# A change to a kernel

A Trainium2 kernel in raw Bass. Each change is traced through the code before it is run; then its result is given, and at the end why.

## The inputs

From the reference program:

~~~python
D_MODEL = 1024
BATCH = 1
SEQ = 1024
DEPTH = 1
RET_HEADS = 4
RET_DK = 128
RET_DV = 256
RET_CHUNK = 128
SWA_HEADS = 8
SWA_KV_HEADS = 2
SWA_DH = 64
WINDOW = 128
D_FF = 4 * D_MODEL
EPS = 1e-6
RET_QK = RET_HEADS * RET_DK
RET_V = RET_HEADS * RET_DV
SWA_Q = SWA_HEADS * SWA_DH
SWA_KV = SWA_KV_HEADS * SWA_DH
IN_SPLITS = (RET_QK, RET_QK, RET_V, RET_V, SWA_Q, SWA_KV, SWA_KV, D_MODEL, D_MODEL)
D_IN = sum(IN_SPLITS)
SPLIT_IDX = tuple(int(i) for i in np.cumsum(IN_SPLITS)[:-1])
MIX_WIDTH = D_MODEL
POOL_WIDTH = MIX_WIDTH // 2
POOL_WINDOWS = (2, 4, 8, 16)
N_POOL_GROUPS = len(POOL_WINDOWS)
POOL_GROUP_WIDTH = POOL_WIDTH // N_POOL_GROUPS
ATTN_WIDTH = MIX_WIDTH - POOL_WIDTH
HEAD_DIM = 64
N_HEADS = ATTN_WIDTH // HEAD_DIM
IN_WIDTH = POOL_WIDTH + 3 * ATTN_WIDTH + N_HEADS
D_FF_2 = 4 * D_MODEL
BLOCK_Q = 128
LN_EPS = 1e-5
NEG_INF = -1e30
ALPHA = float((2.0 * DEPTH) ** 0.25)
BETA = float((8.0 * DEPTH) ** -0.25)
_drawn_inputs = setup_inputs
def setup_inputs(seed=0):
    out = dict(first_inputs(seed))
    for name, value in second_inputs(seed + 1).items():
        if name != "x":
            out[name + "_2"] = value
    return out
def setup_inputs(seed=0):
    import zlib
    import numpy as np
    out = dict(_drawn_inputs(seed))
    spreads = {}
    factors = {'post_mix_norm': 3.557,
     'pre_mlp_norm': 4.133,
     'post_mlp_norm': 4.521,
     'b_f_2': 4.328,
     'pool_scale_2': 3.191,
     'ln2_b_2': 2.667}
    for name, (base, spread) in spreads.items():
        noise = np.random.default_rng([zlib.crc32(name.encode()), seed]).standard_normal(out[name].shape)
        drawn = base * np.exp(spread * noise) if base else spread * noise
        out[name] = __import__('jax').numpy.asarray(drawn.astype(out[name].dtype))
    for name, factor in factors.items():
        out[name] = (out[name] * factor).astype(out[name].dtype)
    return out
~~~

## The kernel

This version passes the check below. Parts that the changes do not touch are left out, as marked.

~~~python
from contextlib import ExitStack
import numpy as np
import concourse.bass as bass
from concourse import mybir
F32 = mybir.dt.float32
F32R = mybir.dt.float32r
BF16 = mybir.dt.bfloat16
ACT = mybir.ActivationFunctionType
ALU = mybir.AluOpType
T = 1024
D = 1024
NT = 8
ALPHA = float(2.0 ** 0.25)
EPS = 1e-6
LN_EPS = 1e-5
NEG = -1e30
# ... lines 17 to 23 stand in the diff
    c[:, 0:128] = np.eye(128)
    c[:, 128:256] = np.where(i[None, :] > i[:, None], NEG, 0.0)
    for h in range(4):
        lg = np.log(1.0 - 2.0 ** (-5.0 - h))
        diff = i[None, :] - i[:, None]
        c[:, 256 + 128 * h:384 + 128 * h] = np.where(diff >= 0, np.exp(lg * np.maximum(diff, 0)), 0.0) * 128 ** -0.5
        c[:, 768 + 128 * h:896 + 128 * h] = np.exp(lg * (i + 1.0))[None, :]
# ... lines 31 to 36 stand in the diff
        b[:, h, :] = np.where((dist >= 0) & (dist < 128), -(2.0 ** -(h + 1.0)) * dist, NEG)
    return c.astype(np.float32), b.reshape(128, 2048).astype(np.float32)
class Engine:
    def __init__(self, sem, e):
        self.sem, self.e, self.count, self.seen = sem, e, 0, {}
    def wait(self, *tokens):
        for t in tokens:
            if t is None:
                continue
            sem, value = t
            if self.seen.get(id(sem), 0) >= value:
                continue
            self.seen[id(sem)] = value
            if self.e is not None:
                self.e.wait_ge(sem, value)
    def do(self, f, *tokens):
        self.wait(*tokens)
        self.count += 1
        if self.e is not None:
            f(self.e).then_inc(self.sem, 1)
        return (self.sem, self.count)
    def run(self, f):
        if self.e is not None:
            f(self.e)
    def now(self):
# ... lines 62 to 71 stand in the diff
class Pipeline:
    def __init__(self, n, *stages):
        self.n, self.stages, self.step = n, stages, 0
    def push(self, *_):
        for lag in reversed(range(len(self.stages))):
            t = self.step - lag
            if 0 <= t < self.n:
                self.stages[lag](t)
        self.step += 1
        if self.step == self.n:
            for _ in range(len(self.stages) - 1):
                self.push()
def interleave(main, side, ratio):
    live = [main, side]
    credit = 0.0
    while live:
        if main in live:
            credit += 1.0
            try:
                next(main)
            except StopIteration:
                live.remove(main)
        else:
            credit += 1e9
        while side in live and credit >= ratio:
            credit -= ratio
            try:
                next(side)
            except StopIteration:
                live.remove(side)
            if main not in live:
                credit = 1e9
def build(nc, wp, x_in, rows, small, cst, swab, poolw, wf, out, sg, cd, yd):
    args = (wp, x_in, rows, small, cst, swab, poolw, wf, out, sg, cd, yd)
    with ExitStack() as ctx:
# ... lines 107 to 109 left out
        for reg, name in ((block.sync, "sp"), (block.scalar, "act"), (block.vector, "dve"), (block.gpsimd, "pool"),
                          (block.tensor, "pe")):
            @reg
            def _(e, name=name):
                said.append(program(nc, ctx, bank_t, made, sems, name, e, *args))
    assert all(d == said[0] for d in said)
    return said[0]
def program(nc, ctx, bank_t, made, sems, turn, engine, wp, x_in, rows, small, cst, swab, poolw, wf, out, sg, cd, yd):
    base = (nc.sbuf_base + 31) // 32 * 32
    def at(name, kb, shape, dt=F32):
        if name not in made:
            made[name] = nc.alloc_sbuf_tensor_at(name, shape, dt, offset=base + int(kb * 1024))
        return made[name]
# ... lines 123 to 126 left out
    banks = Banks(bank_t)
    pe, act, dve, pool, sp = (Engine(sem(f"s_{n}"), engine if n == turn else None) for n in ("pe", "act", "dve", "pool", "sp"))
    descs = []
    mark = {}
    XO, WO, RO, HO, CO, FO = 0, 32, 72, 84, 148, 149.625
    X = at("X", XO, [128, NT, D])
    whi = [at(f"whi{i}", WO + 4 * i, [128, 1024], F32R) for i in range(SLOTS)]
    wlo = [at(f"wlo{i}", WO + 20 + 4 * i, [128, 1024], F32R) for i in range(SLOTS)]
    raw = [at(f"raw{i}", RO + 4 * i, [128, 1024]) for i in range(RAWS)]
    ident = at("ident", CO, [128, 128])
    identb = at("identb", CO + 0.5, [128, 128], BF16)
    maskb = at("maskb", CO + 0.75, [128, 128], BF16)
    st = at("st", CO + 1, [128, 160])
    def H(name):
        return at(name + "hi", HO, [128, NT, T], F32R), at(name + "lo", HO + 32, [128, NT, T], F32R)
    def dma(dst, src, s, value, *tokens):
        sp.wait(*tokens)
        sp.run(lambda e: e.dma_start(dst, src).then_inc(s, 16))
        return (s, value)
    loads = {}
    def load(name, dst, src, *tokens):
        s = loads.setdefault(name, [sem("l_" + name), 0])
        s[1] += 16
# ... lines 150 to 160 stand in the diff
        a = act.do(lambda e: e.activation(whi[s][:, :], r[:, :], ACT.Copy), fetched[n], slot_free.get(n - SLOTS))
        b = dve.do(lambda e: e.tensor_tensor(out=wlo[s][:, :], in0=r[:, :], in1=whi[s][:, :].bitcast(F32),
                                             op=ALU.subtract), a)
        split_tok[n] = (a, b)
        fetch(n + RAWS)
    def ahead(limit):
        while W["split"] < min(limit, NPIECES):
            split(W["split"])
            W["split"] += 1
    def piece(*desc):
        n = W["cur"]
        W["cur"] += 1
        descs.append(desc)
        ahead(n + 1)
        pe.wait(*split_tok[n])
        return n
    def done(n, token):
        slot_free[n] = token
        ahead(n + SLOTS + 1)
    def hl(n):
        return whi[n % SLOTS], wlo[n % SLOTS]
    def mm3(out, sh, sl, mh, ml, first, last):
        pe.run(lambda e: e.matmul(out, sh, mh, start=first, stop=False))
        pe.run(lambda e: e.matmul(out, sh, ml, start=False, stop=False))
        f = lambda e: e.matmul(out, sl, mh, start=False, stop=last)
        if last:
            return pe.do(f)
        pe.run(f)
    def half_product(n, half, hi, lo, evac, *ready):
        wh, wl = hl(n)
        b, P, free = banks.take()
        pe.wait(free, *ready)
        for k in range(8):
            tok = mm3(P[:, :], wh[:, 128 * k:128 * k + 128], wl[:, 128 * k:128 * k + 128],
                      hi[:, k, 512 * half:512 * half + 512], lo[:, k, 512 * half:512 * half + 512], k == 0, k == 7)
            if k == 3:
                yield
        banks.give(b, evac(half, P, tok))
        if half == 1:
            done(n, tok)
        yield
    def feature_major(name, col, hi, lo, evac):
        n = piece("F", name, col)
        for half in range(2):
            yield from half_product(n, half, hi, lo, evac)
    def feature_major_start(name, cols, hi, lo, evacs, ready):
        ns = []
        for half in range(2):
            for c, evac in zip(cols, evacs):
                if half == 0:
                    ns.append(piece("F", name, c))
                run(half_product(ns[cols.index(c)], half, hi, lo, evac, *ready[4 * half + 3]))
    def token_major(name, col, hi, lo, evac):
        ns = [piece("T", name, col, 0), piece("T", name, col, 4)]
        for t in range(NT):
            b, P, free = banks.take()
            pe.wait(free)
# ... lines 218 to 222 left out
            banks.give(b, evac(t, P, tok))
            if t % 4 == 3:
# ... lines 225 to 227 left out
                yield
    def rows_group(name, ks, stat, acc, first, after=None, seed=None):
        mark["pre"] = pe.now()
        ns = [piece("D", name, k) for k in ks]
        for t in range(NT):
            for c in range(2):
                b, P, free = banks.take()
                pe.wait(free)
                for j, k in enumerate(ks):
# ... lines 237 to 241 left out
                if seed is not None:
                    add, ok = seed(t)
                    a = dve.do(lambda e: e.tensor_tensor(out=dst, in0=P[:, :], in1=add[:, 512 * c:512 * c + 512], op=ALU.add),
                               tok, ok, *first)
                elif first:
                    a = act.do(lambda e, dst=dst, P=P: e.activation(dst, P[:, :], ACT.Copy), tok)
                else:
                    a = dve.do(lambda e, dst=dst, P=P: e.tensor_tensor(out=dst, in0=P[:, :], in1=dst, op=ALU.add),
                               tok, act.now() if c == 0 and t == 0 else None, dve.now())
                banks.give(b, a)
# ... lines 252 to 256 left out
            if t % 2:
                yield
    def run(gen):
        for _ in gen:
            pass
    def transpose_split(src, t, hi, lo, tokens, free=()):
        for q in range(2):
            b, P, f = banks.take()
            pe.wait(f, *tokens)
            for j in range(4):
                k = 4 * q + j
                g = lambda e, j=j, k=k, P=P: e.transpose(P[:, 128 * j:128 * j + 128], src[:, 128 * k:128 * k + 128], ident[:, :])
# ... lines 269 to 329 left out
    for q in range(2):
        b, P, f = banks.take()
        pe.wait(f, vs_in)
# ... lines 333 to 358 left out
    def swa_scores(n):
        p = pt_[n % 2]
        j0 = 128 if n == 0 else 0
        last = None
        for mm in range(2):
            pair = [banks.take(), banks.take()]
            for m in range(2 * mm, 2 * mm + 2):
                for g in range(2):
                    b, P, f = pair[g]
                    pe.wait(f, qs_ok)
# ... lines 369 to 371 left out
            for g in range(2):
                b, P, f = pair[g]
                for m in range(2 * mm, 2 * mm + 2):
                    h = 4 * g + m
                    last = dve.do(lambda e: e.tensor_tensor_reduce(
# ... lines 377 to 380 left out
        nm = dve.do(lambda e: e.tensor_scalar(st[:, 32:40], st[:, 24:32], -1.0, None, ALU.mult), last, act.now())
        sk = dve.do(lambda e: e.tensor_tensor(out=st[:, 40:48], in0=st[:, 16:24], in1=st[:, 24:32], op=ALU.subtract), last)
        swa_nm[0] = sk
        for h in range(8):
            ex = act.do(lambda e, h=h: e.activation(p[:, h, j0:256], p[:, h, j0:256], ACT.Exp, bias=st[:, 32 + h:33 + h],
                                                    accum_out=st[:, 48 + h:49 + h]), nm, swa_nm[1])
# ... lines 387 to 395 left out
    def swa_values(n, ready):
        p = pt_[n % 2]
        jts = [1] if n == 0 else [0, 1]
        ob, O, of = banks.take()
        for g in range(2):
            for jt_ in jts:
                b, P, f = banks.take()
                pe.wait(f, ready)
# ... lines 404 to 410 left out
                pe.wait(a, of, vs_ok)
# ... lines 412 to 417 left out
    def swa_all():
        ready = swa_scores(0)
        yield
        for n in range(8):
            nxt = swa_scores(n + 1) if n < 7 else None
            yield
            swa_values(n, ready)
            ready = nxt
# ... lines 426 to 462 left out
    def retention(h):
# ... lines 464 to 470 left out
        for n in range(8):
            c = slice(128 * n, 128 * n + 128)
            b, P, f = banks.take()
            pe.wait(f, rready[h])
# ... lines 475 to 488 left out
            pe.wait(f, s1)
            o = pe.do(lambda e, P=P: e.matmul(P[:, 0:256], ss[n % 2][:, :], rv[i][:, n, :], start=True, stop=n == 0))
            if n > 0:
                pe.wait(q1, s_ok)
                o = pe.do(lambda e, P=P: e.matmul(P[:, 0:256], qtmp[n % 2][:, :], rs[(n - 1) % 2][:, :], start=False, stop=True))
            if n < 7:
                b2, P2, f2 = banks.take()
                pe.wait(f2, k1)
# ... lines 497 to 515 left out
        for m in range(2):
            for q in range(2):
                b, P, f = banks.take()
                pe.wait(f, d)
# ... lines 520 to 565 left out
    for m2 in range(4):
        n = piece("S", "w_swa_out", m2)
        wh, wl = hl(n)
        for mm in range(2):
            m = 2 * m2 + mm
            for half in range(2):
                c = slice(512 * half, 512 * half + 512)
                b, P, f = banks.take()
                pe.wait(f)
                for k in range(4):
                    pe.wait(sw_ok[k])
# ... lines 577 to 588 left out
    for m in range(8):
        n = piece("F", "w_ret_out", m)
        wh, wl = hl(n)
        for half in range(2):
            c = slice(512 * half, 512 * half + 512)
            b, P, f = banks.take()
            pe.wait(f)
            for k in range(8):
                pe.wait(rt_ok[k])
# ... lines 598 to 603 left out
            hi_ = mp[m // 2][:, m % 2, c]
# ... lines 605 to 611 left out
    acc = at("accX", XO, [128, NT, D])
# ... lines 613 to 617 left out
    row_ok = load("row", g1[:, :], rows[1].partition_broadcast(128), swa_dead, ret_dead, pool.now(), dve.now())
    row_ok = load("row", g2[:, :], rows[2].partition_broadcast(128))
    xs_free = [(pool.now(), dve.now())] * 3
    xl = {}
    def fetch_x(t):
        if t < NT:
            xl[t] = load(f"xl{t % 3}", xs[t % 3][:, :], x_in[128 * t:128 * t + 128, :], *xs_free[t % 3])
# ... lines 625 to 629 left out
    def m_square(t):
        r1[t] = act.do(lambda e: e.activation(hj[:, :], acc[:, t, :], ACT.Square, accum_out=st[:, 4 * t:4 * t + 1]),
                       accd[t], mg.get("j"), *z_dead)
        mg["j"] = r1[t]
    def m_residual(t):
        r = rstd(st[:, 4 * t:4 * t + 1], st[:, 4 * t + 1:4 * t + 2], 1.0 / D, EPS, r1[t])
        d = dve.do(lambda e: e.scalar_tensor_tensor(acc[:, t, :], acc[:, t, :], st[:, 4 * t + 1:4 * t + 2], g1[:, :],
                                                    ALU.mult, ALU.mult), r, row_ok)
        r1[t] = pool.do(lambda e: e.tensor_tensor(out=acc[:, t, :], in0=acc[:, t, :], in1=xs[t % 3][:, :], op=ALU.add), d, xl[t])
        xs_free[t % 3] = (r1[t],)
        fetch_x(t + 3)
    def m_square2(t):
        r2[t] = act.do(lambda e: e.activation(hj[:, :], acc[:, t, :], ACT.Square, accum_out=st[:, 4 * t + 2:4 * t + 3]), r1[t], mg["j"])
        mg["j"] = r2[t]
    def m_scale(t):
        r = rstd(st[:, 4 * t + 2:4 * t + 3], st[:, 4 * t + 3:4 * t + 4], 1.0 / D, EPS, r2[t])
        r2[t] = dve.do(lambda e: e.scalar_tensor_tensor(hs[t % 2][:, :], acc[:, t, :], st[:, 4 * t + 3:4 * t + 4], g2[:, :],
                                                        ALU.mult, ALU.mult), r, hs_free[t % 2])
    def m_transpose(t):
        hs_free[t % 2], h2_ok[t] = transpose_split(hs[t % 2], t, hhi2, hlo2, (r2[t],), (mg["x"],))
    mix = Pipeline(NT, m_square, m_residual, m_square2, m_scale, m_transpose)
# ... lines 651 to 653 left out
    for g in range(4):
        if g == 3:
            mg["x"] = pe.now()
        run(rows_group("w_out", [2 * g, 2 * g + 1], lambda k: (mp[k // 2][:, k % 2, :], mlo[:, k, :]), acc, g == 0,
                       mix_after if g == 3 else None))
    def mlp(up, down, hi, lo, ready, acc, first_copy, after, free, tag):
# ... lines 660 to 665 left out
        def up_evac(G, m):
            def evac(half, P, tok):
                i = count[0] % 2
                count[0] += 1
                c = slice(512 * half, 512 * half + 512)
                a = act.do(lambda e: e.activation(rr[i][:, :], P[:, :], ACT.Relu), tok, lastd[i], *free)
                p = pool.do(lambda e: e.tensor_tensor(out=uu[i][:, :], in0=rr[i][:, :], in1=rr[i][:, :], op=ALU.mult), a, lastd[i])
                b = act.do(lambda e: e.activation(uh[G % 2][:, m, c], rr[i][:, :], ACT.Square), a, u_free.get(G - 2))
                lastd[i] = dve.do(lambda e: e.tensor_tensor(out=ul[G % 2][:, m, c], in0=uu[i][:, :],
                                                            in1=uh[G % 2][:, m, c].bitcast(F32), op=ALU.subtract), p, b)
                return a
            return evac
        def up_group(G):
            for m in range(2):
                yield from feature_major(up, 2 * G + m, hi, lo, up_evac(G, m))
            u_ok[G] = dve.now()
        def down_group(G):
            pe.wait(u_ok[G])
            yield from rows_group(down, [2 * G, 2 * G + 1], lambda k: (uh[G % 2][:, k % 2, :], ul[G % 2][:, k % 2, :]), acc,
                                  first_copy and G == 0, after if G == 15 else None)
            u_free[G] = pe.now()
        feature_major_start(up, [0, 1, 2, 3], hi, lo, [up_evac(0, 0), up_evac(0, 1), up_evac(1, 0), up_evac(1, 1)], ready)
        u_ok[0] = u_ok[1] = dve.now()
        for G in range(16):
            if 0 < G < 15:
                run(up_group(G + 1))
            run(down_group(G))
    RR = 64
    acc2 = at("acc2", FO + 32, [128, NT, D])
# ... lines 695 to 697 left out
    ys, y_ok, yd_ok = {}, {}, {}
    def y_square(t):
        if t == 0:
            ys["dead"] = mark["pre"]
            ys["row"] = load("row", g3[:, :], rows[3].partition_broadcast(128), ys["dead"])
        ys["j"] = ys[t] = act.do(lambda e: e.activation(yj[:, :], acc2[:, t, :], ACT.Square, accum_out=st[:, 4 * t:4 * t + 1]),
                                 accd[t], ys["dead"], ys.get("j"))
    def y_residual(t):
        r = rstd(st[:, 4 * t:4 * t + 1], st[:, 4 * t + 1:4 * t + 2], 1.0 / D, EPS, ys[t])
        d = dve.do(lambda e: e.scalar_tensor_tensor(acc2[:, t, :], acc2[:, t, :], st[:, 4 * t + 1:4 * t + 2], g3[:, :],
                                                    ALU.mult, ALU.mult), r, ys["row"])
        ys[t] = pool.do(lambda e: e.tensor_tensor(out=acc[:, t, :], in0=acc[:, t, :], in1=acc2[:, t, :], op=ALU.add), d)
    def y_transpose(t):
        r, y_ok[t] = transpose_split(acc[:, t, :], t, yhi, ylo, (ys[t],), (ys["dead"],))
        a = act.do(lambda e: e.activation(acc[:, t, :], acc[:, t, :], ACT.Copy, scale=ALPHA), r)
        yd_ok[t] = load("yd", yd[t], acc[:, t, :], a)
    mlp1_norm = Pipeline(NT, y_square, y_residual, y_transpose)
    def mlp1_after(t, tok):
        accd[t] = tok
        mlp1_norm.push()
    free1 = (pe.now(), act.now(), dve.now(), pool.now())
# ... lines 719 to 726 stand in the diff
    pr = at("pr", FO + 58, [128, 64])
    pd = at("pd", XO, [128, 4, T])
    cc = at("cc", FO + 64, [8, T])
    ce = at("ce", FO + 68, [8, T])
    wfr = at("wfr", FO + 72, [128, 64])
    wfh = at("wfh", FO + 72.25, [128, 64], F32R)
# ... lines 733 to 739 stand in the diff
    ps_ok = load("ps", st[:, 152:156], small["pool_scale"])
# ... lines 741 to 746 stand in the diff
    mask_ok = dve.do(lambda e: e.tensor_copy(identb[:, :], ident[:, :]), a)
    a = act.do(lambda e: e.activation(wfh[:, :], wfr[:, :], ACT.Copy), wf_ok)
    wfs = dve.do(lambda e: e.tensor_tensor(out=wfl[:, :], in0=wfr[:, :], in1=wfh[:, :].bitcast(F32), op=ALU.subtract), a)
    for half in range(2):
        c = slice(512 * half, 512 * half + 512)
        b, P, f = banks.take()
        pe.wait(f, wfs)
        for k in range(8):
            tok = mm3(P[0:8, :], wfh[:, 8 * k:8 * k + 8], wfl[:, 8 * k:8 * k + 8], yhi[:, k, c], ylo[:, k, c], k == 0, k == 7)
        a = act.do(lambda e: e.activation(cc[:, c], P[0:8, :], ACT.Identity, bias=st[0:8, 159:160]), tok, bf_ok, *freeF)
        banks.give(b, a)
    a1 = act.do(lambda e: e.activation(ce[:, :], cc[:, :], ACT.Abs), a)
    a2 = act.do(lambda e: e.activation(ce[:, :], ce[:, :], ACT.Exp, scale=-1.0), a1)
    a2 = act.do(lambda e: e.activation(ce[:, :], ce[:, :], ACT.Ln, bias=1.0), a2)
    d = dve.do(lambda e: e.tensor_scalar(cc[:, :], cc[:, :], 0.0, None, ALU.min), a1)
    d = dve.do(lambda e: e.tensor_tensor(out=ce[:, :], in0=cc[:, :], in1=ce[:, :], op=ALU.subtract), d, a2)
    d = dve.do(lambda e: e.memset(cc[:, :], 1.0), d)
    c_sum = dve.do(lambda e: e.tensor_tensor_scan(cc[:, :], cc[:, :], ce[:, :], 0.0, ALU.mult, ALU.add), d)
    d = dve.do(lambda e: e.tensor_scalar(ce[:, :], cc[:, :], -1.0, None, ALU.mult), c_sum)
    c_st = load("cst_", cd, ce[:, :], d)
    def pool_differences():
        tok = None
        for g, win in enumerate((2, 4, 8, 16)):
            src, width, i = u2[:, g, :], 1, 0
            while width < win:
                dst = (pA, pB)[i % 2]
                a = dve.do(lambda e: e.tensor_tensor(out=dst[:, width:], in0=src[:, width:], in1=src[:, :T - width], op=ALU.add),
                           tok, u_in)
                tok = dve.do(lambda e: e.tensor_copy(dst[:, 0:width], src[:, 0:width]), tok)
                tok = (tok[0], max(tok[1], a[1]))
                src, width, i = dst, 2 * width, i + 1
                yield
            a = dve.do(lambda e: e.tensor_tensor(out=src[:, 0:16], in0=src[:, 0:16], in1=pr[:, 16 * g:16 * g + 16], op=ALU.mult), tok, pr_ok)
            a = dve.do(lambda e: e.tensor_tensor(out=pd[:, g, 0:16], in0=src[:, 0:16], in1=u2[:, g, 0:16], op=ALU.subtract), a, yd_ok[7])
            tok = dve.do(lambda e: e.scalar_tensor_tensor(pd[:, g, 16:], src[:, 16:], 1.0 / win, u2[:, g, 16:], ALU.mult, ALU.subtract))
            yield
    def qk_products():
        for m in range(4):
            yield from feature_major("q_2", m, yhi, ylo, scaled_to(q2[:, m, :], 0.125, *freeF))
            if m == 0:
                b, P, f = banks.take()
                pe.wait(f, c_sum)
                for t in range(NT):
                    tok = pe.do(lambda e: e.transpose(P[:, 8 * t:8 * t + 8], cc[:, 128 * t:128 * t + 128], ident[0:8, 0:8]))
                banks.give(b, dve.do(lambda e: e.tensor_copy(cT[:, :], P[:, 0:64]), tok))
                qk_["cT"] = dve.now()
            yield from feature_major("k_2", m, yhi, ylo, scaled_to(k2[:, m, :], 1.0, *freeF))
    qk_ = {}
# ... lines 795 to 818 stand in the diff
            c = slice(512 * half, 512 * half + 512)
            b, P, f = banks.take()
            pe.wait(f, pd_ok, pw_ok)
            tok = pe.do(lambda e: e.matmul(P[:, :], pw[:, g, :], pd[:, g, c], start=True, stop=True))
            s = st[:, 152 + g:153 + g]
            h_ = act.do(lambda e: e.activation(chi[g][:, c], P[:, :], ACT.Copy, scale=s), tok, ps_ok, y_dead)
            l_ = dve.do(lambda e: e.scalar_tensor_tensor(clo[g][:, c], P[:, :], s, chi[g][:, c].bitcast(F32),
# ... lines 826 to 946 stand in the diff
    lx = [at(f"lx{i}", FO + 40 + 4 * i, [128, D]) for i in range(3)]
    yr = [at(f"yr{i}", FO + 52 + 4 * i, [128, D]) for i in range(3)]
    a_dead = (pe.now(), act.now(), dve.now())
    yr_free, yr_ok = [a_dead] * 3, {}
    def fetch_y(t):
        if t < NT:
            yr_ok[t] = load(f"yr{t % 3}", yr[t % 3][:, :], yd[t], yd_ok[7], *yr_free[t % 3])
    def seed(t):
        if t not in seeded:
            seeded.add(t)
            if t > 0:
                yr_free[(t - 1) % 3] = (dve.now(),)
                fetch_y(t + 2)
        return yr[t % 3], yr_ok[t]
    seeded = set()
    for t in range(3):
        fetch_y(t)
    row_ok = load("row", lg[:, :], rows[4].partition_broadcast(128), *a_dead)
    row_ok = load("row", lb[:, :], rows[5].partition_broadcast(128))
    lns, z_ok, lx_free, z2_ok = {}, {}, [(), (), ()], {}
    def l_stats(t):
        d = accd[t]
        for c in range(2):
            d = dve.do(lambda e: e.bn_stats(st[:, 12 * t + 6 * c:12 * t + 6 * c + 6], acc[:, t, 512 * c:512 * c + 512]), d, dve.now())
        d = dve.do(lambda e: e.bn_aggr(st[:, 96 + 4 * t:98 + 4 * t], st[:, 12 * t:12 * t + 12]), d)
        v = st[:, 97 + 4 * t:98 + 4 * t]
        d = dve.do(lambda e: e.tensor_scalar(v, v, 1.0, LN_EPS, ALU.mult, ALU.add), d)
        lns[t] = act.do(lambda e: e.activation(v, v, ACT.Sqrt), d)
    def l_scale(t, dst, gain, row, *tokens):
        m, v = st[:, 96 + 4 * t:97 + 4 * t], st[:, 97 + 4 * t:98 + 4 * t]
        r = dve.do(lambda e: e.reciprocal(v, v), lns[t])
        d = dve.do(lambda e: e.tensor_scalar(dst, acc[:, t, :], m, v, ALU.subtract, ALU.mult), r, *tokens)
        lns[t] = pool.do(lambda e: e.tensor_tensor(out=dst, in0=dst, in1=gain[:, :], op=ALU.mult), d, row)
    def l_bias(t, dst, bias, row):
        lns[t] = dve.do(lambda e: e.tensor_tensor(out=dst, in0=dst, in1=bias[:, :], op=ALU.add), lns[t], row)
    def l_transpose(t):
        r, z_ok[t] = transpose_split(lx[t % 3], t, zhi, zlo, (lns[t],), (lnx[0],))
        z2_ok[t] = act.do(lambda e: e.activation(acc[:, t, :], lx[t % 3][:, :], ACT.Copy, scale=ALPHA), lns[t])
        lx_free[t % 3] = (r, z2_ok[t])
    lnx = [None]
    ln1 = Pipeline(NT, l_stats, lambda t: l_scale(t, lx[t % 3][:, :], lg, row_ok, *lx_free[t % 3]),
# ... lines 988 to 991 left out
    for g in range(4):
        pe.wait(cat_ok[2 * g], cat_ok[2 * g + 1])
        lnx[0] = pe.now()
        run(rows_group("w_out_2", [2 * g, 2 * g + 1], lambda k: (chi[k], clo[k]), acc, a_dead, ln1_after if g == 3 else None,
                       seed if g == 0 else None) if g == 0 else
            rows_group("w_out_2", [2 * g, 2 * g + 1], lambda k: (chi[k], clo[k]), acc, False, ln1_after if g == 3 else None))
    fg = at("fg", FO + 32, [128, D])
    fb = at("fb", FO + 36, [128, D])
    frow = load("row", fg[:, :], rows[6].partition_broadcast(128), dve.now(), pool.now(), act.now(), pe.now())
    frow = load("row", fb[:, :], rows[7].partition_broadcast(128))
    outs = []
    def o_out(t):
        outs.append(load("out", out[128 * t:128 * t + 128, :], acc[:, t, :], lns[t]))
    ln2 = Pipeline(NT, l_stats, lambda t: l_scale(t, acc[:, t, :], fg, frow), lambda t: l_bias(t, acc[:, t, :], fb, frow), o_out)
# ... lines 1006 to 1010 left out
    sp.wait(outs[-1])
    assert W["cur"] == NPIECES, W["cur"]
    return descs
def pack(inputs, descs):
# ... lines 1015 to 1023 left out
    for i, name in enumerate(("u_2", "q_2", "k_2", "v_2")):
# ... lines 1025 to 1029 left out
    for n, d in enumerate(descs):
# ... lines 1031 to 1040 left out
def kernel(**inputs):
    import concourse.bacc as _bacc
    from concourse.bass_utils import run_bass_kernel_spmd as _run
    inputs = {k: np.asarray(v) for k, v in inputs.items()}
    nc = _bacc.Bacc("TRN2", target_bir_lowering=False, num_devices=1, dynamic_dma_scratch_size=1024)
    cst, swab = constants()
    arrays = {
# ... lines 1048 to 1050 left out
        "cst_d": cst,
# ... lines 1052 to 1058 left out
    I = {n: nc.dram_tensor(n, a.shape, F32, kind="ExternalInput").ap() for n, a in arrays.items()}
    I["wp_d"] = nc.dram_tensor("wp_d", (NPIECES, 128, 1024), F32, kind="ExternalInput").ap()
    out = nc.dram_tensor("out_d", (T, D), F32, kind="ExternalOutput").ap()
    sg = nc.dram_tensor("sg_d", (16, 128, T), F32, kind="Internal").ap()
    cd = nc.dram_tensor("cd_d", (8, T), F32, kind="Internal").ap()
    yd = nc.dram_tensor("yd_d", (NT, 128, D), F32, kind="Internal").ap()
# ... lines 1065 to 1069 left out
~~~

## The check

Each version is built for the chip and then run in the instruction-level simulator with its race detector on. The run must end, and the outputs must be finite and agree with the reference within bounds. A version can fail by a data race, a semaphore race, a deadlock, NaN or inf, wrong values, a read of memory that it has not written, or a refusal by the build. The simulator fills memory that was never written with NaN and refuses most reads of bytes that still belong to an earlier tile.

## Change 1, to the kernel above

~~~diff
--- before.py
+++ after.py
@@ -17,7 +17,7 @@
 NPIECES = 218
 SLOTS = 5
 RAWS = 3
-CW = 128 + 128 + 512 + 512 + 4 + 64
+CW = 128 + 128 + 512 + 512 + 4 + 64 + 256
 def constants():
     c = np.zeros((128, CW), np.float64)
     i = np.arange(128)
@@ -31,6 +31,8 @@
         c[:, 1280 + h] = np.exp(lg * (127.0 - i)) * 128 ** -0.5
     for g, win in enumerate((2, 4, 8, 16)):
         c[:, 1284 + 16 * g:1300 + 16 * g] = 1.0 / np.minimum(np.arange(16) + 1.0, win)
+    for j in range(2):
+        c[2 * j:2 * j + 2, 1348 + 128 * j:1476 + 128 * j] = 1.0
     b = np.zeros((128, 8, 256), np.float64)
     dist = (i[:, None] + 128) - np.arange(256)[None, :]
     for h in range(8):
@@ -62,10 +64,13 @@
         return (self.sem, self.count) if self.count else None
 class Banks:
     def __init__(self, tensors):
-        self.t, self.at, self.freed = tensors, 0, [None] * len(tensors)
+        self.t, self.freed = tensors, [None] * len(tensors)
+        self.turn(range(len(tensors)))
+    def turn(self, order):
+        self.order, self.at = list(order), 0
     def take(self):
-        b = self.at
-        self.at = (self.at + 1) % len(self.t)
+        b = self.order[self.at]
+        self.at = (self.at + 1) % len(self.order)
         return b, self.t[b], self.freed[b]
     def give(self, b, token):
         self.freed[b] = token
@@ -150,11 +155,12 @@
         return dma(dst, src, s[0], s[1], *tokens)
     raw_sem = [sem(f"raw_{i}") for i in range(RAWS)]
     fetched, split_tok, slot_free = {}, {}, {}
-    W = {"cur": 0, "split": 0}
-    def fetch(n):
-        if n >= NPIECES:
+    W = {"cur": 0, "split": 0, "limit": NPIECES, "late": []}
+    def fetch(n, *tokens):
+        if n >= W["limit"]:
+            W["late"] += [n] if n < NPIECES else []
             return
-        tokens = split_tok[n - RAWS] if n >= RAWS else ()
+        tokens += split_tok[n - RAWS] if n >= RAWS else ()
         fetched[n] = dma(raw[n % RAWS][:, :], wp[n], raw_sem[n % RAWS], 16 * (n // RAWS + 1), *tokens)
     def split(n):
         r, s = raw[n % RAWS], n % SLOTS
@@ -719,8 +725,9 @@
     mlp("w_up", "w_down", hhi2, hlo2, h2_ok, acc2, True, mlp1_after, free1, "a")
     q2 = at("q2", FO, [128, 4, T])
     k2 = at("k2", FO + 16, [128, 4, T])
-    vhi = at("vhi", FO + 32, [128, NT, 512], F32R)
-    vlo = at("vlo", FO + 48, [128, NT, 512], F32R)
+    vhi = [at("vhi", FO + 32, [128, NT, 768], F32R)[:, s, :] for s in range(NT)]
+    vlo = [at("vlo", FO + 56, [128, 5, 768], F32R)[:, s, :] for s in range(5)] + \
+          [at("vlo5", XO + 16, [128, 3, 768], F32R)[:, s, :] for s in range(3)]
     u2 = at("u2", FO + 32, [128, 4, T])
     pA = at("pA", FO + 48, [128, T])
     pB = at("pB", FO + 52, [128, T])
@@ -733,7 +740,8 @@
     wfl = at("wfl", FO + 72.5, [128, 64], F32R)
     cT = at("cT", FO + 72.75, [128, 64])
     rm = at("rmask", FO + 59, [128, 128])
-    pw = at("pw", XO + 16, [128, 4, 128])
+    pw = at("pw", XO + 29, [128, 4, 128])
+    selr = at("selr", XO + 27, [4, 256])
     freeF = (pe.now(), act.now(), dve.now(), pool.now())
     wf_ok = load("wf", wfr[:, :], wf, *freeF)
     bf_ok = load("bf", st[0:8, 159:160], small["b_f"])
@@ -741,6 +749,7 @@
     mk_ok = load("mask", rm[:, :], cst[:, 128:256])
     pr_ok = load("pr", pr[:, :], cst[:, 1284:1348])
     pw_ok = load("pw", pw[:, :, :], poolw, yd_ok[7])
+    sel_in = load("sel", selr[:, :], cst[0:4, 1348:1604], yd_ok[7])
     feature_major_start("u_2", [0, 1, 2, 3], yhi, ylo, [scaled_to(u2[:, m, :], 1.0, *freeF) for m in range(4)], y_ok)
     u_in = act.now()
     a = dve.do(lambda e: e.tensor_copy(maskb[:, :], rm[:, :]), mk_ok)
@@ -795,24 +804,44 @@
     interleave(qk_products(), pool_differences(), 1.5)
     cT_ok = qk_["cT"]
     qk_ok, pd_ok = act.now(), dve.now()
-    QS = [at(f"QS{i}", XO + 4 * i, [128, T], F32R) for i in range(2)]
-    KH = [at(f"KH{i}", XO + 8 + 4 * i, [128, T], F32R) for i in range(2)]
-    KL = [at(f"KL{i}", XO + 16 + 4 * i, [128, T], F32R) for i in range(2)]
-    nb = [at(f"nb{i}", XO + 24 + 4 * i, [128, T]) for i in range(2)]
+    QS = [[at(f"QS{p}{j}", (HO + 32, XO)[p] + 4 * j, [128, T], F32R) for j in range(2)] for p in range(2)]
+    KH = [[at(f"KH{p}{j}", (HO + 40, XO + 8)[p] + 4 * j, [128, T], F32R) for j in range(2)] for p in range(2)]
+    KL = [at(f"KL{t}", FO + 16 + 4 * t, [128, T], F32R) for t in range(4)]
+    stack_ok = {}
+    def stack(t, *tokens):
+        for j in range(2):
+            own, other = slice(64 * j, 64 * j + 64), slice(64 - 64 * j, 128 - 64 * j)
+            q, k = q2[own, t, :], k2[own, t, :]
+            a = act.do(lambda e: e.activation(QS[t % 2][j][own, :], q, ACT.Copy), qk_ok, *tokens)
+            act.do(lambda e: e.activation(KH[t % 2][j][own, :], k, ACT.Copy))
+            b_ = act.do(lambda e: e.activation(KH[t % 2][j][other, :], k, ACT.Copy))
+            pool.do(lambda e: e.tensor_tensor(out=QS[t % 2][j][other, :], in0=q, in1=QS[t % 2][j][own, :].bitcast(F32),
+                                              op=ALU.subtract), a, pool.now())
+            pool.do(lambda e: e.tensor_tensor(out=KL[t][own, :], in0=k, in1=KH[t % 2][j][own, :].bitcast(F32), op=ALU.subtract),
+                    b_, pool.now())
+        stack_ok[t] = (b_, pool.now())
+    selm = at("selm", XO + 31, [4, 256], F32R)
+    sel_ok = act.do(lambda e: e.activation(selm[:, :], selr[:, :], ACT.Copy), sel_in)
+    for V, value in ((vhi, 1.0), (vlo, 0.0)):
+        for s in range(NT):
+            v = V[s].rearrange("p (a c) -> p a c", a=4)[:, :, 64:128]
+            pool.do(lambda e: e.memset(v.bitcast(F32), value), pd_ok, mask_ok, c_st, cT_ok, yd_ok[7])
+    ends_ok = pool.now()
+    W["limit"] = W["cur"] + 4 + SLOTS
     for vh in range(2):
         def ev(t, P, tok):
-            hi_, lo_ = vhi[:, t, 256 * vh:256 * vh + 256], vlo[:, t, 256 * vh:256 * vh + 256]
-            a = act.do(lambda e: e.activation(hi_, P[:, 0:256], ACT.Copy), tok, pd_ok, mask_ok)
-            return dve.do(lambda e: e.tensor_tensor(out=lo_, in0=P[:, 0:256], in1=hi_.bitcast(F32), op=ALU.subtract), a)
+            hi_, lo_ = (V[t].rearrange("p (a b c) -> p a b c", a=4, b=3)[:, 2 * vh:2 * vh + 2, 0:3:2, :] for V in (vhi, vlo))
+            src = P[:, 0:256].rearrange("p (a b c) -> p a b c", a=2, b=2)
+            a = act.do(lambda e: e.activation(hi_, src, ACT.Copy), tok, pd_ok, mask_ok)
+            return dve.do(lambda e: e.tensor_tensor(out=lo_, in0=src, in1=hi_.bitcast(F32), op=ALU.subtract), a, c_st, cT_ok)
         run(token_major("v_2", 256 * vh, yhi, ylo, ev))
-    v_ok = dve.now()
+    v_ok = (dve.now(), ends_ok)
+    raw_dead = (act.now(), dve.now())
     y_dead = pe.now()
-    chi = [at(f"chi{k}", HO + 4 * k, [128, T], F32R) for k in range(4)] + \
-          [at("chi4", HO + 32, [128, T], F32R), at("chi5", HO + 40, [128, T], F32R),
-           at("chi6", FO, [128, T], F32R), at("chi7", FO + 8, [128, T], F32R)]
-    clo = [at(f"clo{k}", HO + 16 + 4 * k, [128, T], F32R) for k in range(4)] + \
-          [at("clo4", HO + 36, [128, T], F32R), at("clo5", HO + 44, [128, T], F32R),
-           at("clo6", FO + 4, [128, T], F32R), at("clo7", FO + 16, [128, T], F32R)]
+    stack(0, y_dead)
+    chi = [at(f"chi{k}", kb, [128, T], F32R) for k, kb in enumerate((HO, HO + 4, HO + 8, HO + 12, FO, FO + 8, FO + 12, FO + 24))]
+    clo = [at(f"clo{k}", kb, [128, T], F32R)
+           for k, kb in enumerate((HO + 16, HO + 20, HO + 24, HO + 28, FO + 4, FO + 16, FO + 20, HO + 60))]
     cat_ok = {}
     for g in range(4):
         for half in range(2):
@@ -826,121 +855,147 @@
                                                          ALU.mult, ALU.subtract), h_)
             banks.give(b, l_)
         cat_ok[g] = l_
-    pd_dead = pe.now()
-    sx = [[at(f"sx{i}{j}", HO + 48 + 8 * i + 4 * j, [128, T]) for j in range(2)] for i in range(2)]
-    PH = [at(f"PH{i}", FO + 64 + 2 * i, [128, 512], F32R) for i in range(2)]
-    PL = [at(f"PL{i}", FO + 68 + 2 * i, [128, 512], F32R) for i in range(2)]
-    s_free, p_free2, fa = [None] * 2, [(pd_dead, c_st, cT_ok)] * 2, {"n": 0}
-    items = [(t, i) for t in range(4) for i in range(8)]
-    nb_ok, stack_ok = {}, {}
+    pd_dead = pw_dead = pe.now()
+    P_ = [at(f"P{i}", HO + 56 + 2 * i, [128, 512]) for i in range(2)]
+    rl = at("rl", XO + 29, [128, 512])
+    PH = [at(f"PH{i}", RO + 2 * i, [128, 512], F32R) for i in range(3)]
+    PL = [at(f"PL{i}", RO + 6 + 2 * i, [128, 512], F32R) for i in range(3)]
+    nb = [at("nb0", HO + 48, [128, T]), at("nb1", XO + 25, [128, T])]
+    nmr = [at(f"nmr{i}", HO + 52 + 2 * i, [4, 512], F32R) for i in range(2)]
+    nh = at("nh", FO + 72, [128, 8], F32R)
+    n4 = at("n4", FO + 72.0625, [128, 16])
+    nct = at("nct", FO + 72.25, [128, 64])
+    nct_ok = dve.do(lambda e: e.tensor_scalar(nct[:, :], cT[:, :], -1.0, None, ALU.mult), cT_ok, wfs)
+    items = [(t, Q) for t in range(4) for Q in range(2)]
+    nb_ok, nmr_ok, item_done, fa = {}, {}, {}, {}
     def fetch_nb(t, *tokens):
         for j in range(2):
             nb_ok[2 * t + j] = load(f"nb{j}", nb[j][:, :], cd[2 * t + j].partition_broadcast(128), c_st, *tokens)
-    def stack(t, *tokens):
-        for j in range(2):
+    def maxima(idx):
+        t, Q = items[idx]
+        p, mx = t % 2, st[:, 32 * (idx % 2):32 * (idx % 2) + 16]
+        for ii in range(4):
+            i = 4 * Q + ii
+            for j in range(2):
+                own = slice(64 * j, 64 * j + 64)
+                for ch in range(Q + 1):
+                    w = 512 if ch < Q else 128 * ii + 128
+                    qc, kc = slice(128 * i, 128 * i + 128), slice(512 * ch, 512 * ch + w)
+                    b, P, f = banks.take()
+                    pe.wait(f, *stack_ok[t])
+                    pe.run(lambda e: e.matmul(P[:, 0:w], QS[p][j][:, qc], KH[p][j][:, kc], start=True, stop=False))
+                    g = lambda e: e.matmul(P[:, 0:w], QS[p][j][own, qc], KL[t][own, kc], start=False, stop=ch < Q)
+                    if ch == Q:
+                        pe.wait(mask_ok)
+                        pe.run(g)
+                        tok = pe.do(lambda e: e.matmul(P[:, w - 128:w], identb[:, :], maskb[:, :], start=False, stop=True))
+                    else:
+                        tok = pe.do(g)
+                    mo = mx[:, 8 * ch + 2 * ii + j:8 * ch + 2 * ii + j + 1]
+                    d = dve.do(lambda e: e.tensor_tensor_reduce(out=P[:, 0:w], in0=P[:, 0:w], in1=nb[j][:, kc], scale=1.0, scalar=NEG,
+                                                                op0=ALU.add, op1=ALU.max, accum_out=mo), tok, nb_ok[2 * t + j])
+                    banks.give(b, d)
+                yield
+        m = mx[:, 8 * Q:8 * Q + 8]
+        if Q:
+            d = dve.do(lambda e: e.tensor_tensor(out=m, in0=m, in1=mx[:, 0:8], op=ALU.max), d)
+            if t < 3:
+                fetch_nb(t + 1, d)
+        m3 = m.rearrange("p (i j) -> p i j", j=2)
+        cq = cT[:, 32 * Q:32 * Q + 32].rearrange("p (i h) -> p i h", h=8)[:, :, 2 * t:2 * t + 2]
+        d = dve.do(lambda e: e.tensor_tensor(out=m3, in0=m3, in1=cq, op=ALU.add), d, cT_ok)
+        d = dve.do(lambda e: e.tensor_tensor(out=m3, in0=cq, in1=m3, op=ALU.subtract), d)
+        h_ = dve.do(lambda e: e.tensor_copy(nh[:, :], m), d)
+        n3 = n4[:, :].rearrange("p (a two) -> p a two", two=2)
+        dve.do(lambda e: e.tensor_copy(n3[:, :, 0], nh[:, :].bitcast(F32)), h_, fa.get("n4"))
+        d = dve.do(lambda e: e.tensor_tensor(out=n3[:, :, 1], in0=m, in1=nh[:, :].bitcast(F32), op=ALU.subtract))
+        yield
+        b, P, f = banks.take()
+        pe.wait(f, d)
+        for ii in range(4):
+            tok = pe.do(lambda e: e.transpose(P[0:4, 128 * ii:128 * ii + 128], n4[:, 4 * ii:4 * ii + 4], ident[:, :]))
+        fa["n4"] = tok
+        nmr_ok[idx] = act.do(lambda e: e.activation(nmr[idx % 2][:, :], P[0:4, :], ACT.Copy), tok, item_done.get(idx - 2), y_dead)
+        banks.give(b, nmr_ok[idx])
+    P_free, PHL_free, rl_free = [()] * 2, [raw_dead] * 3, [None, None]
+    def weights(n, idx, j, k):
+        t, Q = items[idx]
+        p, own = t % 2, slice(64 * j, 64 * j + 64)
+        q0 = max(512 * Q, 128 * k)
+        w = 512 * Q + 512 - q0
+        kc = slice(128 * k, 128 * k + 128)
+        diag = q0 == 128 * k
+        b, P, f = banks.take()
+        pe.wait(f, nmr_ok[idx], sel_ok, *stack_ok[t])
+        pe.run(lambda e: e.matmul(P[:, 0:w], selm[:, 128 * j:128 * j + 128], nmr[idx % 2][:, 512 - w:512], start=True, stop=False))
+        pe.run(lambda e: e.matmul(P[:, 0:w], KH[p][j][:, kc], QS[p][j][:, q0:q0 + w], start=False, stop=False))
+        g = lambda e: e.matmul(P[:, 0:w], KL[t][own, kc], QS[p][j][own, q0:q0 + w], start=False, stop=not diag)
+        if diag:
+            pe.run(g)
+            tok = pe.do(lambda e: e.matmul(P[:, 0:128], maskb[:, :], identb[:, :], start=False, stop=True))
+        else:
+            tok = pe.do(g)
+        bias = nct[:, 8 * k + 2 * t + j:8 * k + 2 * t + j + 1]
+        h_ = act.do(lambda e: e.activation(PH[n % 3][:, 0:w], P[:, 0:w], ACT.Exp, bias=bias), tok, nct_ok, y_dead, *PHL_free[n % 3])
+        a = act.do(lambda e: e.activation(P_[n % 2][:, 0:w], P[:, 0:w], ACT.Exp, bias=bias), *P_free[n % 2])
+        banks.give(b, a)
+        d = dve.do(lambda e: e.tensor_tensor(out=PL[n % 3][:, 0:w], in0=P_[n % 2][:, 0:w], in1=PH[n % 3][:, 0:w].bitcast(F32),
+                                             op=ALU.subtract), a)
+        P_free[n % 2] = (d,)
+        return w, (h_, a, d)
+    def values(n, idx, j, k, made_):
+        t, Q = items[idx]
+        w, ok = made_
+        vc = slice(192 * t + 64 * j, 192 * t + 64 * j + 128)
+        last = k == 4 * Q + 3
+        ob = 6 + j
+        O = banks.t[ob]
+        if k == 0:
+            pe.wait(banks.freed[ob])
+        pe.wait(*v_ok, *ok)
+        for V, W_, a, z in ((vhi, PH, k == 0, False), (vlo, PH, False, False), (vhi, PL, False, last)):
+            tok = pe.do(lambda e: e.matmul(O[:, 512 - w:512], V[k][:, vc], W_[n % 3][:, 0:w], start=a, stop=z))
+        PHL_free[n % 3] = (tok,)
+        if last:
             own, other = slice(64 * j, 64 * j + 64), slice(64 - 64 * j, 128 - 64 * j)
-            q, k = q2[own, t, :], k2[own, t, :]
-            a = act.do(lambda e: e.activation(QS[j][own, :], q, ACT.Copy), qk_ok, *tokens)
-            b_ = act.do(lambda e: e.activation(KH[j][own, :], k, ACT.Copy))
-            act.do(lambda e: e.activation(KH[j][other, :], k, ACT.Copy))
-            dve.do(lambda e: e.tensor_tensor(out=QS[j][other, :], in0=q, in1=QS[j][own, :].bitcast(F32), op=ALU.subtract), a)
-            dve.do(lambda e: e.tensor_tensor(out=KL[j][own, :], in0=k, in1=KH[j][own, :].bitcast(F32), op=ALU.subtract), b_)
-            dve.do(lambda e: e.tensor_tensor(out=KL[j][other, :], in0=k, in1=KH[j][own, :].bitcast(F32), op=ALU.subtract))
-            stack_ok[2 * t + j] = (act.now(), dve.now())
-    def scores(idx):
-        t, i = items[idx]
-        nk = 128 * (i + 1)
-        done_ = []
-        for j in range(2):
-            s = sx[idx % 2][j]
-            col = 8 * (idx % 2) + 4 * j
-            nm, ls, prev = st[:, col + 2:col + 3], st[:, col + 3:col + 4], NEG
-            for c0 in range(0, nk, 512):
-                w = min(512, nk - c0)
-                diag = c0 + w == nk
-                b, P, f = banks.take()
-                pe.wait(f, *stack_ok[2 * t + j])
-                pe.run(lambda e: e.matmul(P[:, 0:w], QS[j][:, 128 * i:128 * i + 128], KH[j][:, c0:c0 + w], start=True, stop=False))
-                g = lambda e: e.matmul(P[:, 0:w], QS[j][:, 128 * i:128 * i + 128], KL[j][:, c0:c0 + w], start=False, stop=not diag)
-                if diag:
-                    pe.wait(mask_ok)
-                    pe.run(g)
-                    tok = pe.do(lambda e: e.matmul(P[:, w - 128:w], identb[:, :], maskb[:, :], start=False, stop=True))
-                else:
-                    tok = pe.do(g)
-                mo = st[:, col + c0 // 512:col + c0 // 512 + 1]
-                last = dve.do(lambda e: e.tensor_tensor_reduce(
-                    out=s[:, c0:c0 + w], in0=P[:, 0:w], in1=nb[j][:, c0:c0 + w], scale=1.0, scalar=prev, op0=ALU.add,
-                    op1=ALU.max, accum_out=mo), tok, nb_ok[2 * t + j], s_free[idx % 2], last_max(), y_dead)
-                fa["max"] = last
-                banks.give(b, last)
-                prev = mo
-            cq = cT[:, 8 * i + 2 * t + j:8 * i + 2 * t + j + 1]
-            d = dve.do(lambda e: e.scalar_tensor_tensor(nm, prev, cq, cq, ALU.add, ALU.subtract, reverse1=True), last, cT_ok)
-            a = act.do(lambda e: e.activation(s[:, 0:nk], s[:, 0:nk], ACT.Exp, bias=nm, accum_out=ls), d)
-            done_.append((s, ls, a))
-        if i == 7 and t < 3:
-            fetch_nb(t + 1, last)
-            stack(t + 1, pe.now())
-        return [normalise(s, ls, nk, a) for s, ls, a in done_]
-    def last_max():
-        return fa.get("max")
-    def normalise(s, ls, nk, a):
-        r = dve.do(lambda e: e.reciprocal(ls, ls), a)
-        return dve.do(lambda e: e.tensor_scalar(s[:, 0:nk], s[:, 0:nk], ls, None, ALU.mult), r)
-    def transposed(idx, q, ready):
-        t, i = items[idx]
-        b, P, f = banks.take()
-        pe.wait(f, *ready)
-        ks_ = range(2 * q, min(2 * q + 2, i + 1))
-        for k in ks_:
-            for j in range(2):
-                c = 256 * (k - 2 * q) + 128 * j
-                tok = pe.do(lambda e: e.transpose(P[:, c:c + 128], sx[idx % 2][j][:, 128 * k:128 * k + 128], ident[:, :]))
-        s_free[idx % 2] = tok
-        p = fa["n"] % 2
-        fa["n"] += 1
-        w = 256 * len(ks_)
-        a = act.do(lambda e: e.activation(PH[p][:, 0:w], P[:, 0:w], ACT.Copy), tok, *p_free2[p])
-        d = dve.do(lambda e: e.tensor_tensor(out=PL[p][:, 0:w], in0=P[:, 0:w], in1=PH[p][:, 0:w].bitcast(F32), op=ALU.subtract), a)
-        banks.give(b, d)
-        return ks_, p, (a, d)
-    def weighted(idx, O, part):
-        t, i = items[idx]
-        ks_, p, ok = part
-        pe.wait(*ok)
-        for k in ks_:
-            c = 256 * (k - ks_[0])
-            v = slice(128 * t, 128 * t + 128)
-            args = [(vhi, PH, k == 0, False), (vhi, PL, False, False), (vlo, PH, False, k == i)]
-            for V, Q, first, last in args:
-                tok = pe.do(lambda e: e.matmul(O[:, 0:256], V[:, k, v], Q[p][:, c:c + 256], start=first, stop=last))
-        p_free2[p] = (tok,)
-        return tok
-    fetch_nb(0, yd_ok[7])
-    stack(0, pd_dead)
-    pe.wait(v_ok)
-    ready = scores(0)
-    for idx in range(32):
-        t, i = items[idx]
-        later = scores(idx + 1) if idx < 31 else None
-        ob, O, of = banks.take()
-        n = (i + 2) // 2
-        part = transposed(idx, 0, ready)
-        pe.wait(of)
-        for q in range(n):
-            nxt = transposed(idx, q + 1, ready) if q + 1 < n else None
-            tok = weighted(idx, O, part)
-            part = nxt
-        for j in range(2):
-            r = slice(64 * j, 64 * j + 64)
-            hi_, lo_ = chi[4 + t][r, 128 * i:128 * i + 128], clo[4 + t][r, 128 * i:128 * i + 128]
-            src = O[r, 128 * j:128 * j + 128]
-            a = act.do(lambda e: e.activation(hi_, src, ACT.Copy), tok, y_dead, dve.now())
-            last = dve.do(lambda e: e.tensor_tensor(out=lo_, in0=src, in1=hi_.bitcast(F32), op=ALU.subtract), a)
-        banks.give(ob, last)
-        cat_ok[4 + t] = last
-        ready = later
+            hi_, lo_ = chi[4 + t][own, 512 * Q:512 * Q + 512], clo[4 + t][own, 512 * Q:512 * Q + 512]
+            d = dve.do(lambda e: e.reciprocal(rl[own, :], O[other, :]), tok, rl_free[j], pw_dead)
+            d = dve.do(lambda e: e.tensor_tensor(out=rl[own, :], in0=O[own, :], in1=rl[own, :], op=ALU.mult), d)
+            banks.give(ob, d)
+            a = act.do(lambda e: e.activation(hi_, rl[own, :], ACT.Copy), d, y_dead, *stack_ok[min(t + 1, 3)])
+            rl_free[j] = pool.do(lambda e: e.tensor_tensor(out=lo_, in0=rl[own, :], in1=hi_.bitcast(F32), op=ALU.subtract),
+                                 a, pool.now())
+            cat_ok[4 + t] = rl_free[j]
+            if j:
+                item_done[idx] = tok
+    steps = [(idx, j, k) for idx, (t, Q) in enumerate(items) for j in range(2) for k in range(4 * Q + 4)]
+    banks.turn(range(6))
+    fetch_nb(0, y_dead, sel_ok)
+    run(maxima(0))
+    LAG = 2
+    made_ = {}
+    side, credit = iter(()), 0.0
+    for n in range(len(steps) + LAG):
+        if n < len(steps):
+            idx, j, k = steps[n]
+            t, Q = items[idx]
+            if j == 0 and k == 0:
+                run(side)
+                side = maxima(idx + 1) if idx < 7 else iter(())
+                per = 10.0 / (8 * Q + 8 - 1)
+            made_[n] = weights(n, idx, j, k)
+            if Q == 0 and j == 0 and k == 3 and t < 3:
+                stack(t + 1, item_done.get(idx - 1, pd_dead), pd_dead)
+            credit += per
+            while credit >= 1:
+                credit -= 1
+                next(side, None)
+        if n >= LAG:
+            values(n - LAG, *steps[n - LAG], made_.pop(n - LAG))
+    banks.turn(range(8))
+    W["limit"] = NPIECES
+    for n in W["late"]:
+        fetch(n, pe.now())
     zhi, zlo = H("z")
     lg = at("lg", FO + 32, [128, D])
     lb = at("lb", FO + 36, [128, D])
~~~

### Trace

1. Hunks in order.
- `CW` grows by 256; `constants` puts ones in rows 2j, 2j+1 of columns 1348+128j.
- `Banks` gains `turn(order)`.
- `fetch` gains `W["limit"]`, a `late` list and extra tokens.
- `vhi`/`vlo` become 768-wide slots: FO+32..56, FO+56..71 and XO+16..25.
- `pw` moves to XO+29; `selr` is new at XO+27, with one new load.
- The attention setup gets new `QS/KH/KL` places, `stack` partly on GpSimd, ones and zeros set by memset, a new `ev`, and new `chi/clo` places.
- The attention loop is replaced by `maxima`, `weights` and `values`, with PSUM banks 0..5 rotating and 6, 7 as accumulators. `rl`, `P_`, `PH`, `PL`, `nb`, `nmr`, `nh`, `n4`, `nct` are new or moved. Withheld fetches follow at the end.

2. Constants. The old width is 128+128+512+512+4+64 = 1348, so the new columns are 1348..1603 and `cst[0:4, 1348:1604]` fits. `n4` column 4ii+2j+two becomes row 2j+two after the transpose, matching the ones in rows 2j and 2j+1.

3. Withheld fetches. Could a raw buffer be awaited but never loaded, or loaded over `PH`? Let cur = c when the limit is set to c+9. The earlier `done(c-1)` split through c+4 and fetched through c+7. The four v pieces split through c+8. Only c+8 is newly fetched; c+9, c+10 and c+11 go to `late`. Everything fetched is split before `raw_dead`. `PH` and `PL` use RO..RO+12, the first exponential waits `raw_dead`, and the late fetches wait `pe.now()`, after the last matmul on `PH`/`PL`. The fetch is safe both ways.

4. V layout. Per t there are 192 columns: v even, ends, v odd. `vc` for j=0 is 0..127, so output rows 0..63 are values and 64..127 the sum; for j=1 the roles swap. `own`/`other` agree. `ev` writes b = 0 and 2 of 3, and the memset fills columns 64..127. The memset waits `pd_ok, mask_ok, c_st, cT_ok, yd_ok[7]`, which cover `u2`, `pr`, `rm`, `ce`, `cc` and X. The values matmuls wait `v_ok`, including `ends_ok`.

5. `stack`. KL[t] overlays k2[:, t]. GpSimd subtracts in place only after `b_`, the last ScalarE read of k. Its own earlier output is waited for by `pool.now()`. That covers every TensorE reader of QS0 and KH0.

6. `chi4..7` over q2 and KL. At t=0, chi4 = q2[0] and clo4 = q2[1]; the write waits `stack_ok[1]`, both ScalarE and GpSimd parts. At t=1, chi5 = q2[2] waits stack 2, and clo5 = KL[0], last read by TensorE at idx 1, before `tok`. At t=3, chi7 = KL[2] is dead and clo7 sits at HO+60, after `y_dead`. These are ordered.

7. `maxima`. At Q=0 only mx[0:8] is written and used; at Q=1 columns 0..7 and 8..15 are both written, then combined. `nb` is reloaded after `d`, later than its last reader. nb1 covers XO+25..29 and so also `selr`; `fetch_nb(0, y_dead, sel_ok)` closes that. `nmr[idx%2]` waits `item_done[idx-2]`. Ten `next` calls finish the generator; at the fastest rate of 10/7 per step this is no earlier than the seventh step, while the needed entry is set at the second.

8. PSUM. Temporaries rotate over 0..5; j=0 uses bank 6 and j=1 bank 7. First use waits `banks.freed[ob]`, and `give(ob, d)` carries the multiply, the last VectorE reader of O. GpSimd touches only SBUF, so no PSUM rule for that engine is broken. No two open groups share a bank.

9. PH rotation. weights(n) waits `PHL_free[n % 3]`, the token of values(n-3), which was issued in trip n-1. The matmul is already ahead of weights(n) on TensorE, so no circular wait arises. The last two values trips, n=96 and 97, drain steps 94 and 95.

10. clo7 against z. zlo[:, 7, :] is also HO+60..64, and group g=3 reads clo7 while z is written. Token block t occupies the same 512 bytes in both. The z write for t depends on `accd[t]`, which depends on the matmuls for t. Ordered.

11. End of attention against the next writer of X. `rl` is XO+29..31. `accX` starts at XO with 4 KiB per t, so acc[:, 7, 256:768] is exactly XO+29..31. The readers of `rl` are VectorE (the in-place multiply), ScalarE (`hi_`) and, last, GpSimd: `rl_free[j] = pool.do(... out=lo_, in0=rl[own, :] ...)`. After idx 7, does anything make VectorE wait for that GpSimd read before it writes acc[:, 7, :]?

12. The writer in g=0 is `dve.do(... out=dst ...), tok, ok, *first)`, with `first = a_dead = (pe.now(), act.now(), dve.now())`. GpSimd is absent. The last `act.now()` precedes the GpSimd subtraction, since that subtraction waits on it.

13. Other paths from GpSimd. `pe.wait(cat_ok[2 * g], cat_ok[2 * g + 1])` at g=0 waits cat_ok[0] and [1], which are VectorE tokens. cat_ok[7], the final GpSimd token, is waited for only at g=3, after all of g=0 has written acc. `yr` loads wait `yd_ok[7]` and `a_dead`; weight splits use ScalarE and VectorE; late fetches wait TensorE. `rl_free` from idx 7 is consumed by no later reciprocal. Thus the GpSimd reads of idx 7 and VectorE's g=0, t=7 write of the same bytes have no chain between them.

14. Could distance in time save it? The write comes many matmuls later, so the values are probably right, but the Trainium skill says the engines are parallel and ordered only through semaphores. The removed code had no GpSimd work here, so this three-engine token set now misses one reader. Lines 988 to 991 are left out; they sit before `for g in range(4)`, and nothing printed suggests a GpSimd wait there.

15. Remaining places. `nct` over wfh waits `cT_ok`, which follows the TensorE use. `rl` over `pw` waits `pw_dead`. `lg`, `lx` and `yr` lie over TensorE-read V and are covered by `a_dead`. Whether the build accepts memset data, written through an fp32 view, as float32r matmul input, the printed lines do not show.

16. Weighing. The arithmetic, bank use and waits inside the attention trace clean. One unordered pair remains: GpSimd's last reads of `rl` against VectorE's first write of acc[:, 7, :] in the output projection. It is present in program order on every schedule, though far apart in time. The forecast is a reported data race; the doubt is whether the detector judges by order or by actual overlap.

Verdict before the run: it fails with a data race (chance of passing: 27 in 100).

### Result

The version failed with a data race.

~~~text
RaceCondition: Single-core race (core 0)
WRITE(accX_427) without proper synchronization with prior op READ(rl_805) which is Pool instruction #196, but this WRITE is only synchronized with Pool instructions through #195.
Prior Instruction I-8875 :  PL TensorTensor wait:S[s_pool]>=190 out=[dt.float32r@clo7_802_set+512:[[1024, 64], [1, 512]]] in=[dt.float32@rl_805_set:[[512, 64], [1, 512]], dt.float32@chi7_794_set+512:[[1024, 64], [1, 512]]] op=AluOpType.subtract  update:S[s_pool]++1
Current Instruction I-6910 : DVE TensorTensor wait:S[l_yr1]>=48 out=[dt.float32@accX_427_set+7168:[[8192, 128], [1, 512]]] in=[dt.float32@bank6_set:[[512, 128], [1, 512]], dt.float32@yr1_847_set:[[1024, 128], [1, 512]]] op=AluOpType.add  update:S[s_dve]++1
~~~

## Trying a fix

Steps 11 to 13 found this: Pool instruction #196 reads `rl_805` on 64 partitions while writing `clo7`; I-6910 writes `accX` at element 7168, block t=7, c=0, synchronized only through #195. `a_dead` must carry Pool's last token; one entry covers the group and its loads.

~~~diff
--- before.py
+++ after.py
@@ -1002,5 +1002,5 @@
     lx = [at(f"lx{i}", FO + 40 + 4 * i, [128, D]) for i in range(3)]
     yr = [at(f"yr{i}", FO + 52 + 4 * i, [128, D]) for i in range(3)]
-    a_dead = (pe.now(), act.now(), dve.now())
+    a_dead = (pe.now(), act.now(), dve.now(), pool.now())
     yr_free, yr_ok = [a_dead] * 3, {}
     def fetch_y(t):
~~~

With `pool.now()` in `a_dead`, `*first` makes VectorE wait for the final `rl` subtraction before its first `acc` write, c=1 included. That subtraction needs only earlier attention work, so no circular wait appears, and no memory or semaphore is added. The remaining risk is what the race hid: later phases, left-out lines, and the numerical comparison, which this run never reached. The odds favour passing. Chance of passing: 85 in 100.

The patched version passed the check.

The pass confirms that the Pool token in `a_dead` closes the reported pair and that no other fault shows in the simulator; the patched version was not run on a chip. It cures the fault. Blocks that do not overlap `rl`, and the loads that take `a_dead`, now wait too, so their overlap with Pool's last subtractions is given up. The printed lines show no other place to mend.

## Why change 1 failed

The deciding rule is the message's: a write must be synchronized with prior reads of its bytes. The Trainium skill's architecture overview calls unsynced concurrent access to the same memory a real hazard. Before the change VectorE made the last split itself, so the three tokens sufficed.

On a chip, nothing orders the pair; the many matmuls between make a clash unlikely, not run. If it came, `clo7` would be built from overwritten `rl`.

The trace in hindsight. The forecast of a data race was right. Steps 11 to 13 decided it, and they hold in what they conclude: the overlap of `rl` with block t = 7, `GpSimd is absent` from `a_dead`, and the last Pool token met only at g = 3.

The reason in step 12 fits only the j = 1 subtraction. The reported one is for j = 0, since `rl_805_set` stands without an offset and so starts at partition 0; the last ScalarE copy does not wait for it either.

Step 3 leans on unseen lines of `token_major` for its `done` calls, step 10 on unseen lines that set `accd`, and step 14 guesses that left-out lines hold no Pool wait. The message settles that guess. The pass of the patched version settles step 15's doubt about memset data for the build and simulator only.

To carry over. When work in a phase moves to another engine, check which later tensor reuses the bytes that this engine reads or writes, new scratch buffers included. The set of tokens that frees those bytes must cover the engine's last access to them, by its own token or through another wait that already follows that access.
